# Reassigning PSUM banks in the expert stage: current token rows held in two banks, with query, score and table banks rotated to make room

A Trainium2 kernel in raw Bass, reviewed for correctness before it was run.

## The reference

~~~python
import jax, jax.numpy as jnp
from jax import lax
import numpy as np
D_MODEL = 1024
BATCH = 1
SEQ = 512
DEPTH = 1
GRID_W = 64
CTX_LEN = 256
D_CONV = 512
CONV_W = 3
D_RWKV = 512
HEAD_SIZE = 64
N_RWKV_HEADS = D_RWKV // HEAD_SIZE
D_MIX = D_CONV + D_RWKV
D_DECAY_LORA = 64
D_AAA_LORA = 64
D_GATE_LORA = 128
COL_SIZES = (D_CONV, D_CONV, D_CONV, D_RWKV, D_RWKV, D_RWKV, D_GATE_LORA, D_DECAY_LORA, D_DECAY_LORA, D_AAA_LORA, D_AAA_LORA)
COL_SPLITS = (512, 1024, 1536, 2048, 2560, 3072, 3200, 3264, 3328, 3392)
D_IN_PROJ = 3 * D_CONV + 3 * D_RWKV + D_GATE_LORA + 2 * D_DECAY_LORA + 2 * D_AAA_LORA
N_KEYS = 128
N_EXPERTS = N_KEYS * N_KEYS
PEER_HEADS = 8
PEER_TOPK = 16
D_QUERY = 256
D_HALF = D_QUERY // 2
PEER_CHUNK = 128
NORM_EPS = 1e-6
LNX_EPS = 64e-5
kernel_name = 'hybrid_conv_rwkv7_peer_dit_layer'
def _rmsnorm(x, g):
    xf = x.astype(jnp.float32)
    xf = xf * lax.rsqrt(jnp.mean(xf * xf, axis=-1, keepdims=True) + NORM_EPS)
    return xf.astype(x.dtype) * g
def _modulate(h, shift, scale):
    return h * (1 + scale) + shift
def _neighbours(z):
    pad = [(0, 0)] * (z.ndim - 2) + [(1, 1), (0, 0)]
    zp = jnp.pad(z, pad)
    return zp[..., :-2, :], zp[..., 2:, :]
def _conv3(z, w):
    prev, nxt = _neighbours(z)
    return w[0] * prev + w[1] * z + w[2] * nxt
def _token_shift(z, mu_prev, mu_next):
    prev, nxt = _neighbours(z)
    return z + mu_prev * (prev - z) + mu_next * (nxt - z)
def _wkv_scan(s0, r, w, k, v, kk, a, reverse):
    xs = tuple(jnp.moveaxis(z, 1, 0) for z in (r, w, k, v, kk, a))
    def step(s, inp):
        r_t, w_t, k_t, v_t, kk_t, a_t = inp
        sa = jnp.einsum('bhvk,bhk->bhv', s, kk_t)
        s = (s * w_t[:, :, None, :]
             - sa[..., :, None] * (kk_t * a_t)[:, :, None, :]
             + v_t[..., :, None] * k_t[:, :, None, :])
        return s, jnp.einsum('bhvk,bhk->bhv', s, r_t)
    s_fin, ys = lax.scan(step, s0, xs, reverse=reverse)
    return s_fin, jnp.moveaxis(ys, 0, 1)
def _token_mixer(h, s0_fwd, s0_bwd, on_grid, with_output, w_in, w_out, conv_w, tshift_mu,
                 decay_w0, decay_w2, iclr_a0, iclr_a2, gate_w2, k_k, k_a, r_k, lnx_g, lnx_b):
    bsz, length, _ = h.shape
    (xb, xc_gate, xc, r, k, v, g_lo, wf_lo, wb_lo, af_lo, ab_lo) = jnp.split(h @ w_in, COL_SPLITS, axis=-1)
    def heads(z):
        return z.astype(jnp.float32).reshape(bsz, length, N_RWKV_HEADS, HEAD_SIZE)
    r = _token_shift(r, tshift_mu[0, 0], tshift_mu[1, 0])
    k = _token_shift(k, tshift_mu[0, 1], tshift_mu[1, 1])
    v = _token_shift(v, tshift_mu[0, 2], tshift_mu[1, 2])
    r_h, k_h, v_h = heads(r), heads(k), heads(v)
    kk = k_h * k_k.astype(jnp.float32).reshape(N_RWKV_HEADS, HEAD_SIZE)
    kk = kk * lax.rsqrt(jnp.sum(kk * kk, axis=-1, keepdims=True) + 1e-12)
    k_a_h = k_a.astype(jnp.float32).reshape(N_RWKV_HEADS, HEAD_SIZE)
    finals, outs = [], []
    for d, (lo_w, lo_a, s0) in enumerate(((wf_lo, af_lo, s0_fwd), (wb_lo, ab_lo, s0_bwd))):
        logw = -jax.nn.softplus(-(decay_w0[d] + jnp.tanh(lo_w) @ decay_w2[d]).astype(jnp.float32)) - 0.5
        decay = heads(jnp.exp(-jnp.exp(logw)))
        a = heads(jax.nn.sigmoid(iclr_a0[d] + lo_a @ iclr_a2[d]))
        k_d = k_h * (1 + (a - 1) * k_a_h)
        s_fin, y_d = _wkv_scan(s0, r_h, decay, k_d, v_h, kk, a, reverse=(d == 1))
        finals.append(s_fin)
        outs.append(y_d)
    if not with_output:
        return None, finals[0], finals[1]
    y = outs[0] + outs[1]
    mu = jnp.mean(y, axis=-1, keepdims=True)
    var = jnp.mean(jnp.square(y - mu), axis=-1, keepdims=True)
    y = ((y - mu) * lax.rsqrt(var + LNX_EPS)).reshape(bsz, length, D_RWKV) * lnx_g + lnx_b
    bonus = jnp.sum(r_h * k_h * r_k.astype(jnp.float32), axis=-1, keepdims=True) * v_h
    y = (y + bonus.reshape(bsz, length, D_RWKV)).astype(h.dtype)
    y_rwkv = y * (jax.nn.sigmoid(g_lo) @ gate_w2)
    z = xc_gate * xc
    if on_grid:
        rows = length // GRID_W
        z = _conv3(z.reshape(bsz, rows, GRID_W, D_CONV), conv_w).reshape(bsz, length, D_CONV)
    else:
        z = _conv3(z, conv_w)
    y_conv = xb * z
    out = jnp.concatenate([y_conv, y_rwkv], axis=-1) @ w_out
    return out, finals[0], finals[1]
def _peer(h, wq, subkeys, u, v):
    bsz, length, dim = h.shape
    chunks = h.reshape(-1, PEER_CHUNK, dim)
    def chunk_fn(hc):
        q = (hc @ wq).reshape(PEER_CHUNK, PEER_HEADS, 2, D_HALF)
        s = jnp.einsum('chsd,hskd->chsk', q, subkeys)
        vals, idx = lax.top_k(s, PEER_TOPK)
        cand = vals[:, :, 0, :, None] + vals[:, :, 1, None, :]
        cand_idx = idx[:, :, 0, :, None] * N_KEYS + idx[:, :, 1, None, :]
        sc, pos = lax.top_k(cand.reshape(PEER_CHUNK, PEER_HEADS, PEER_TOPK * PEER_TOPK), PEER_TOPK)
        ex = jnp.take_along_axis(cand_idx.reshape(PEER_CHUNK, PEER_HEADS, PEER_TOPK * PEER_TOPK), pos, axis=-1)
        g = jax.nn.softmax(sc.astype(jnp.float32), axis=-1).astype(hc.dtype)
        act = jax.nn.gelu(jnp.einsum('chkd,cd->chk', u[ex], hc), approximate=False)
        return jnp.einsum('chk,chkd->cd', g * act, v[ex])
    return lax.map(chunk_fn, chunks).reshape(bsz, length, dim)
def setup_inputs(seed: int = 0) -> dict:
    key = jax.random.key(seed)
    ks = jax.random.split(key, 25)
    L, D = DEPTH, D_MODEL
    def nrm(k, shape, s):
        return jax.random.normal(k, shape, jnp.float32) * s
    return {
        'x': nrm(ks[0], (BATCH, SEQ, D), 1.0),
        'c': nrm(ks[1], (BATCH, D), 1.0),
        'ctx': nrm(ks[2], (BATCH, CTX_LEN, D), 1.0),
        'c_ctx': nrm(ks[3], (D,), 1.0),
        'w_mod': nrm(ks[4], (L, D, 6 * D), 0.5 * D ** -0.5),
        'b_mod': nrm(ks[5], (L, 6 * D), 0.01),
        'norm_gains': 1.0 + nrm(ks[6], (L, 4, D), 0.05),
        'w_in': nrm(ks[7], (L, D, D_IN_PROJ), D ** -0.5),
        'w_out': nrm(ks[8], (L, D_MIX, D), D_MIX ** -0.5),
        'conv_w': nrm(ks[9], (L, CONV_W, D_CONV), CONV_W ** -0.5),
        'tshift_mu': jax.random.uniform(ks[10], (L, 2, 3, D_RWKV), jnp.float32, 0.0, 0.5),
        'decay_w0': jax.random.uniform(ks[11], (L, 2, D_RWKV), jnp.float32, -6.0, 0.0),
        'decay_w2': nrm(ks[12], (L, 2, D_DECAY_LORA, D_RWKV), 0.5 * D_DECAY_LORA ** -0.5),
        'iclr_a0': nrm(ks[13], (L, 2, D_RWKV), 0.5),
        'iclr_a2': nrm(ks[14], (L, 2, D_AAA_LORA, D_RWKV), 0.5 * D_AAA_LORA ** -0.5),
        'gate_w2': nrm(ks[15], (L, D_GATE_LORA, D_RWKV), D_GATE_LORA ** -0.5),
        'k_k': 0.85 + nrm(ks[16], (L, D_RWKV), 0.05),
        'k_a': 1.0 + nrm(ks[17], (L, D_RWKV), 0.05),
        'r_k': nrm(ks[18], (L, N_RWKV_HEADS, HEAD_SIZE), 0.1),
        'lnx_g': 1.0 + nrm(ks[19], (L, D_RWKV), 0.05),
        'lnx_b': nrm(ks[20], (L, D_RWKV), 0.01),
        'peer_wq': nrm(ks[21], (L, D, PEER_HEADS * D_QUERY), D ** -0.5),
        'peer_subkeys': nrm(ks[22], (L, PEER_HEADS, 2, N_KEYS, D_HALF), D_HALF ** -0.5),
        'peer_u': nrm(ks[23], (L, N_EXPERTS, D), D ** -0.5),
        'peer_v': nrm(ks[24], (L, N_EXPERTS, D), D ** -0.5),
    }
def reference(x, c, ctx, c_ctx, w_mod, b_mod, norm_gains, w_in, w_out, conv_w, tshift_mu,
              decay_w0, decay_w2, iclr_a0, iclr_a2, gate_w2, k_k, k_a, r_k, lnx_g, lnx_b,
              peer_wq, peer_subkeys, peer_u, peer_v):
    bsz = x.shape[0]
    s_zero = jnp.zeros((bsz, N_RWKV_HEADS, HEAD_SIZE, HEAD_SIZE), jnp.float32)
    for l in range(DEPTH):
        last = l == DEPTH - 1
        mp = dict(w_in=w_in[l], w_out=w_out[l], conv_w=conv_w[l], tshift_mu=tshift_mu[l],
                  decay_w0=decay_w0[l], decay_w2=decay_w2[l], iclr_a0=iclr_a0[l], iclr_a2=iclr_a2[l],
                  gate_w2=gate_w2[l], k_k=k_k[l], k_a=k_a[l], r_k=r_k[l], lnx_g=lnx_g[l], lnx_b=lnx_b[l])
        ng = norm_gains[l]
        mod_lat = (jax.nn.silu(c) @ w_mod[l] + b_mod[l])[:, None, :]
        sh1, sc1, gt1, sh2, sc2, gt2 = jnp.split(mod_lat, 6, axis=-1)
        mod_ctx = jax.nn.silu(c_ctx) @ w_mod[l] + b_mod[l]
        csh1, csc1, cgt1, csh2, csc2, cgt2 = jnp.split(mod_ctx, 6, axis=-1)
        hc = _modulate(_rmsnorm(ctx, ng[0]), csh1, csc1)
        yc, st_fwd, st_bwd = _token_mixer(hc, s_zero, s_zero, False, not last, **mp)
        hx = _modulate(_rmsnorm(x, ng[0]), sh1, sc1)
        yx, _, _ = _token_mixer(hx, st_fwd, st_bwd, True, True, **mp)
        x = x + gt1 * _rmsnorm(yx, ng[1])
        if not last:
            ctx = ctx + cgt1 * _rmsnorm(yc, ng[1])
        hx = _modulate(_rmsnorm(x, ng[2]), sh2, sc2)
        x = x + gt2 * _rmsnorm(_peer(hx, peer_wq[l], peer_subkeys[l], peer_u[l], peer_v[l]), ng[3])
        if not last:
            hc = _modulate(_rmsnorm(ctx, ng[2]), csh2, csc2)
            ctx = ctx + cgt2 * _rmsnorm(_peer(hc, peer_wq[l], peer_subkeys[l], peer_u[l], peer_v[l]), ng[3])
    return x
_drawn_inputs = setup_inputs
def setup_inputs(seed=0):
    import zlib
    import numpy as np
    out = dict(_drawn_inputs(seed))
    spreads = {}
    factors = {'lnx_b': 5.396}
    for name, (base, spread) in spreads.items():
        noise = np.random.default_rng([zlib.crc32(name.encode()), seed]).standard_normal(out[name].shape)
        drawn = base * np.exp(spread * noise) if base else spread * noise
        out[name] = __import__('jax').numpy.asarray(drawn.astype(out[name].dtype))
    for name, factor in factors.items():
        out[name] = (out[name] * factor).astype(out[name].dtype)
    return out
~~~

## The kernel before

This version passed the check below.

Parts that the change does not touch are left out, as marked.

~~~python
import concourse.bass as bass
from concourse import mybir
from contextlib import ExitStack
F32 = mybir.dt.float32
U32 = mybir.dt.uint32
ALU = mybir.AluOpType
ACT = mybir.ActivationFunctionType
AX = mybir.AxisListType
P = 128
D = 1024
KT = D // P
T = 512
TC = 256
TT = T + TC
NT = T // P
NTC = TC // P
GRID = 64
DH = 64
PAIRS = 4
C = 64
NCH = TT // C
NXC = T // C
NB = 4
NORM_EPS = 1e-6
LNX_EPS = 64e-5
DECAY = 0.6065306597126334
HEADS = 8
KEYS = 128
TOPK = 16
ROWS = [(0, 1, 16), (1, 1, 8), (2, 1, 5), (3, 1, 4), (4, 1, 3), (5, 3, 2), (8, 8, 1)]
PAIR_STEPS = 40
NCAND = sum(m * w for _, m, w in ROWS)
(MP_R, MP_K, MP_V, MN_R, MN_K, MN_V, W0_F, W0_B, A0_F, A0_B, K_K, K_A, R_K, LNX_G, LNX_B,
 CV0, CV1, CV2) = range(18)
NPAR = 18
(C0_R, C0_K, C0_V, OMKA) = range(18, 22)
NPP = 22
LINKS = 14
SUB = 16
TRI = DH // SUB * (SUB * DH + SUB)
RING = 8
def layer(nc, x, c, ctx_in, c_ctx, w_mod, b_mod, norm_gains, w_in, w_out, conv_w, tshift_mu,
          decay_w0, decay_w2, iclr_a0, iclr_a2, gate_w2, k_k, k_a, r_k, lnx_g, lnx_b,
          peer_wq, peer_subkeys, peer_u, peer_v, out):
    with ExitStack() as stack:
        _layer(nc, stack, x, c, ctx_in, c_ctx, w_mod, b_mod, norm_gains, w_in, w_out, conv_w, tshift_mu,
               decay_w0, decay_w2, iclr_a0, iclr_a2, gate_w2, k_k, k_a, r_k, lnx_g, lnx_b,
               peer_wq, peer_subkeys, peer_u, peer_v, out)
def _layer(nc, stack, x, c, ctx_in, c_ctx, w_mod, b_mod, norm_gains, w_in, w_out, conv_w, tshift_mu,
           decay_w0, decay_w2, iclr_a0, iclr_a2, gate_w2, k_k, k_a, r_k, lnx_g, lnx_b,
           peer_wq, peer_subkeys, peer_u, peer_v, out):
    ARENA = 53120
    MOD = ARENA - 2048 - 7 * D
    arena = stack.enter_context(nc.sbuf_tensor("arena", [P, ARENA], F32))
    psum = [stack.enter_context(nc.psum_tensor(f"bank{i}", [P, 512], F32)) for i in range(8)]
    class Cut:
        def __init__(self, at, end=ARENA):
            self.at, self.end = at, end
        def __call__(self, *shape):
            n = 1
            for s in shape:
                n *= s
            a = arena[:, self.at:self.at + n]
            self.at += n
            assert self.at <= self.end, (self.at, self.end)
            if len(shape) == 2:
                a = a.rearrange("p (a b) -> p a b", b=shape[1])
            elif len(shape) == 3:
                a = a.rearrange("p (a b c) -> p a b c", b=shape[1], c=shape[2])
            elif len(shape) == 4:
                a = a.rearrange("p (a b c d) -> p a b c d", b=shape[1], c=shape[2], d=shape[3])
            return a
    def sem(name):
        return stack.enter_context(nc.semaphore(name))
# ... lines 75 to 82 left out
    eps = keep(4)
    silu_col = keep(KT, 2)
    yconv = keep(PAIRS, T)
    bonus = keep(PAIRS, T)
    gate = keep(PAIRS, T)
    pc_all = keep(2 * PAIRS, NCH)
    KEEP_END = keep.at
    cut = Cut(KEEP_END)
    hT = cut(KT, TT)
    wring = cut(3, KT, P)
    s3 = cut.at
    ctxn = cut(NTC, D)
    wm = cut(8, KT, 2 * P)
    prow = cut(P)
    prow2 = cut(P)
# ... lines 98 to 100 left out
    pcolA = cut(P)
    cc = cut(2, KT)
    ccs = cut(2, KT)
    ssq = cut(8)
    rstd = cut(8)
    tab = cut(KT, 2)
    assert cut.at <= ARENA - 2048
    cut = Cut(s3)
    lo_w = cut(TT)
# ... lines 110 to 135 left out
    CONV_BANKS = [(0, 2, 3), (5, 6, 7)]
# ... lines 137 to 139 left out
    CO, XO = 1, TC + 3
# ... lines 141 to 144 left out
    NBD = cut(2, NB, P)
    MBD0 = cut(2, NB, P)
    ZZ = cut(2, NB, P)
    XX = cut(2, NB, P)
    AA = cut(2, NB, P)
    ysum = cut(PAIRS, NXC, DH)
    BKTs, MBDs = [BKT0, cut(2, NB, P)], [MBD0, cut(2, NB, P)]
    LE = cut(3, 2, NB * P)
    LO = cut(3, 2, NB * P)
    QQ = cut(3, 2, NB * P)
    KVP = cut(3, 2, NB * P)
    SV = cut(3, 2, NB * P)
    RB = cut(2, P)
    TMPS = cut(2, P)
# ... lines 159 to 163 left out
    assert cut.at <= MOD
    cut = Cut(ARENA - 2048)
    msk_e = cut(2, P)
    msk_o = cut(2, P)
# ... lines 168 to 170 left out
    sub_ident = cut(SUB, SUB)
    cut = Cut(MOD, ARENA - 2048)
    wmr = cut(KT, 256)
    silb = cut(KT, P)
    rows = cut(4, D)
    g1row, sh2row, a2row, g2row = (rows[:, i, :] for i in range(4))
    cut = Cut(KEEP_END + 8192)
    H2N = cut(NT, D)
    SC = arena[:, KEEP_END:KEEP_END + (NT + 1) * 2048].rearrange("p (t h k) -> p t h k", h=2 * HEADS, k=KEYS)
    brow = arena[:, KEEP_END:KEEP_END + 7 * D]
    ysq = H2N.rearrange("p a b -> p (a b)")[:, 2048:4096].rearrange("p (a x v) -> p a x v", x=NXC, v=DH)
    assert cut.at == KEEP_END + 8192 + 4096
    h2T = cut(KT, T)
    YT = h2T.rearrange("p a b -> p (a b)").rearrange("p (i c) -> p i c", c=P)
    u_ring = cut(RING, D)
    v_ring = cut(RING, D)
    wo = u_ring
    wqA = v_ring.rearrange("p s (k n) -> p s k n", k=KT)
    square_dump5 = cut(D)
    stats5 = cut(96)
    yrw = arena[:, ARENA - 2048:].rearrange("p (a b) -> p a b", b=T)
    normed5 = arena[:, KEEP_END:KEEP_END + D]
    h2cur = arena[:, ARENA - 2048:ARENA - 1024]
    out_tile = arena[:, ARENA - 1024:]
    cut = Cut(cut.at, MOD + 6 * D)
    diag = cut(4, P)
    SCs = cut(2, 2, KEYS)
    scores_left = cut(2, KEYS)
    one_hot = cut(TOPK, NCAND)
    v16a = cut(TOPK)
    i16 = cut(2, TOPK)
    cand = cut(64)
    cand_left = cut(64)
    iot = cut(64)
    top = cut(TOPK)
    pos = cut(TOPK)
    idx = cut(4, TOPK)
    neg_largest = cut(2)
    prob = cut(TOPK)
    exp_sum = cut(2)
    softmax_w = cut(2, TOPK)
    acts = cut(2, TOPK)
    gelu_dot = cut(2, TOPK)
    expert_w = cut(2, TOPK)
    final_stats = cut(8)
    table_bank = psum[5]
    v16b = table_bank[:, 0:16]
    i16fb = table_bank[:, 16:32]
    posf = table_bank[:, 32:48]
    expert_f32 = table_bank[:, 48:64]
    cand_number = table_bank[:, 64:128]
    v16 = [v16a, v16b]
    square_dump = gate.rearrange("p a b -> p (a b)")[:, 0:512]
    wq2 = yconv.rearrange("p a b -> p (a b)").rearrange("p (s k n) -> p s k n", s=2, k=KT)
    skn = gate.rearrange("p a b -> p (a b)").rearrange("p (s n) -> p s n", n=P)
    skT = bonus.rearrange("p a b -> p (a b)").rearrange("p (s n) -> p s n", n=P)
    qT = arena[:, KEEP_END + 2048:KEEP_END + 3072].rearrange("p (s n) -> p s n", n=T)
    qB = gate.rearrange("p a b -> p (a b)")[:, 1024:1024 + 6 * P].rearrange("p (s n) -> p s n", n=3 * P)
    def v3(a):
        return a.rearrange("p (i c) -> p i c", c=P)
    bk_dram = nc.dram_tensor("bk_scratch", [2 * PAIRS, P, NCH * P], F32, kind="Internal").ap()
    kr_dram = nc.dram_tensor("kr_scratch", [2 * PAIRS, P, NCH * P], F32, kind="Internal").ap()
    vs_dram = nc.dram_tensor("vs_scratch", [PAIRS, P, NCH * P], F32, kind="Internal").ap()
    tri_dram = nc.dram_tensor("tri_scratch", [2 * 2 * NB * TRI], F32, kind="Internal").ap()
    inv_dram = nc.dram_tensor("inv_scratch", [2, 2 * NB * 8, SUB * SUB], F32, kind="Internal").ap()
# ... lines 236 to 321 left out
    queries_done = sem("queries")
    queries_moved = sem("queries_moved")
    scores_done = sem("scores")
    scores_moved = sem("scores_moved")
    late_queries = sem("late_queries")
    late_queries_moved = sem("late_queries_moved")
    late_scores_done = sem("late_scores")
    late_scores_moved = sem("late_scores_moved")
    iota_made = sem("iota_made")
    scores_staged = sem("scores_staged")
# ... lines 332 to 346 left out
    passed = sem("waits_passed")
    block = stack.enter_context(nc.Block())
    x_v = x[0].rearrange("(t p) d -> t p d", p=P)
    ctx_v = ctx_in[0].rearrange("(t p) d -> t p d", p=P)
    wmod_v = w_mod[0].rearrange("(p k) n -> p k n", k=KT)
    win_v = w_in[0].rearrange("(k p) n -> p k n", p=P)
    def credit(engine, semaphore, n):
# ... lines 354 to 358 left out
    ORDER = [[0, 1, 2], [0, 2, 1]]
    ITEMS = [[0, 1, 2, 3], [3, 2, 1, 0]]
    FP = {"bkT": 1, "vT": 2, "kv": 3, "ge": 4, "go": 5, "nT": 6}
    FS = {"bkT": 1, "vT": 2, "m": 3}
    FV = {"kv": 1, "ge": 2, "go": 3}
    BP = {"a0": 1, "z0": 2, "a1": 3, "t0": 4, "x1": 5, "q": 6}
    BS = {"x0": 1, "q": 2}
    BV = {"z": 1, "x": 2, "a0": 3, "z0": 4, "a1": 5, "x1": 6}
    NFP, NFS, NFV, NBP, NBS, NBV = (len(t) for t in (FP, FS, FV, BP, BS, BV))
    SUB_STEPS = 2 * (SUB - 2) + 2
    NBLK = 3 * PAIRS
    def bcast(m, rows, cols):
        w = cols.stop - cols.start
        return m[rows, cols].unsqueeze(1).broadcast_to([rows.stop - rows.start, NB, w])
    MOD_BLOCKS = [[0], [1], [2, 3]]
    LOW, HIGH, ALL = slice(0, DH), slice(DH, P), slice(0, P)
# ... lines 375 to 503 left out
    def pool4(pool):
# ... lines 505 to 512 left out
        pool.wait_ge(n_zeroed, 6)
        nc.gpsimd.tensor_copy(silb, silu_col[:, :, 0:1].broadcast_to([P, KT, P])).then_inc(silu_spread, 1)
        S = slice(0, 8 * 2 * NB)
        inv, tri = sub_inv[S, 0], sub[S]
# ... lines 517 to 539 left out
    def scalar4(act):
# ... lines 541 to 563 left out
        def front_copies(p, b):
            n = 3 * p + b
            for d in range(2):
                act.wait_ge(front_products[d], NFP * n + FP["bkT"])
                if n >= 2:
                    act.wait_ge(back_products[d], NBP * (n - 2) + BP["q"])
                nc.scalar.activation(BKTs[n % 2][:, d], v3(W1[d][:, :]), ACT.Identity).then_inc(front_scalar[d], 1)
                act.wait_ge(front_products[d], NFP * n + FP["vT"])
                if p:
                    act.wait_ge(state_read[d], 12 * (p - 1) + 4 * b + 4)
                    act.wait_ge(state_written[d], 11 * (p - 1) + min(4 * b + 4, 11))
                nc.scalar.activation(v3(SV[:, b, d]), v3(W2[d][:, :]), ACT.Identity).then_inc(front_scalar[d], 1)
        def front_turned(p, b):
            n = 3 * p + b
            for d in range(1, -1, -1):
                act.wait_ge(front_products[d], NFP * n + FP["nT"])
                nc.scalar.activation(MBDs[n % 2][:, d], v3(W2[d][:, :]), ACT.Identity).then_inc(front_scalar[d], 1)
        def front(p, b):
            front_copies(p, b)
            front_turned(p, b)
        def do(p, b, nxt, chain):
# ... lines 585 to 597 left out
            for d in range(2):
                act.wait_ge(back_products[d], NBP * n + BP["t0"])
                nc.scalar.activation(XX[:, d], v3(W2[d][:, :]), ACT.Identity).then_inc(back_scalar[d], 1)
            if chain:
                chain_copies(chain, 2, 1)
# ... lines 603 to 606 left out
            for d in range(2):
                act.wait_ge(back_products[d], NBP * n + BP["q"])
                if p:
                    act.wait_ge(chunk_applied[d], 12 * (p - 1) + 4 * b + 4)
                nc.scalar.activation(v3(QQ[:, b, d]), v3(W2[d][:, :]), ACT.Identity).then_inc(back_scalar[d], 1)
            if chain:
                chain_copies(chain, 3, 1)
# ... lines 614 to 618 left out
    def vector4(dve):
        def split(cp, cb, i):
# ... lines 621 to 625 left out
            for d in range(2):
# ... lines 627 to 630 left out
                nc.vector.scalar_tensor_tensor(TMPS[:, d], v3(SV[:, cb, d])[:, ci], pc_all[:, 2 * cp + d, c:c + 1],
                                               v3(KVP[:, cb, d])[:, ci], ALU.mult, ALU.add).then_inc(state_decayed[d], 1)
        def advance(cp, cb, i):
            if (cb, i) == (2, 3):
# ... lines 635 to 654 left out
        def even_products(p, b):
            n = 3 * p + b
            BKT = BKTs[n % 2]
            for d in range(2):
# ... lines 659 to 667 left out
                nc.vector.tensor_tensor(BKT[LOW, d, :, DH:P], g[LOW, :, DH:P], bcast(msk_e[:, d], LOW, slice(DH, P)), ALU.mult)
                nc.vector.tensor_tensor(v3(LE[:, b, d])[HIGH], g[HIGH], bcast(msk_e[:, d], HIGH, ALL), ALU.mult).then_inc(front_vector[d], 1)
        def masked_odd(p, b):
            n = 3 * p + b
            BKT = BKTs[n % 2]
# ... lines 673 to 690 left out
        def do(p, b, nxt, chain):
# ... lines 692 to 708 left out
            for d in range(2):
                dve.wait_ge(back_products[d], NBP * n + BP["a0"])
                nc.vector.tensor_tensor(AA[:, d], v3(W1[d][:, :]), bcast(lvl[:, d, 0], ALL, ALL), ALU.mult).then_inc(back_vector[d], 1)
            if chain:
                advance(*chain, 1)
            for d in range(2):
                dve.wait_ge(back_products[d], NBP * n + BP["z0"])
                nc.vector.tensor_tensor(ZZ[:, d], v3(W2[d][:, :]), ZZ[:, d], ALU.add).then_inc(back_vector[d], 1)
            if chain:
                split(*chain, 2)
            for d in range(2):
                dve.wait_ge(back_products[d], NBP * n + BP["a1"])
                nc.vector.tensor_tensor(AA[:, d], v3(W1[d][:, :]), bcast(lvl[:, d, 1], ALL, ALL), ALU.mult).then_inc(back_vector[d], 1)
            if chain:
                advance(*chain, 2)
            for d in range(2):
                dve.wait_ge(back_products[d], NBP * n + BP["x1"])
                nc.vector.tensor_tensor(XX[:, d], v3(W1[d][:, :]), XX[:, d], ALU.add).then_inc(back_vector[d], 1)
            if chain:
                split(*chain, 3)
# ... lines 729 to 737 left out
    def tensor4(pe):
        def read_state(cp, cb, i):
            for d in range(2):
                ci = ITEMS[d][i]
                if i == 0:
                    pe.wait_ge(reads_loaded[d], 32 * (3 * cp + cb) + 32)
                if not (cb == 0 and i == 0):
                    pe.wait_ge(state_written[d], 11 * cp + 4 * cb + i)
                yc = 8 * cp + max(4 * (cb - 1) + i, 0)
                if yc:
                    pe.wait_ge(y_from_state[d], yc)
                if cp or cb or i:
                    pe.wait_ge(state_read_split[d], 12 * cp + 4 * cb + i)
                nc.tensor.matmul(C1[d][:, 0:DH], v3(LE[:, cb, d])[:, ci], v3(SV[:, cb, d])[:, ci, 0:DH], start=True, stop=True)
                nc.tensor.matmul(C1[d][:, DH:P], v3(LO[:, cb, d])[:, ci], v3(SV[:, cb, d])[:, ci, DH:P], start=True,
                                 stop=True).then_inc(state_read[d], 1)
        def apply_chunk(cp, cb, i):
            for d in range(2):
# ... lines 756 to 762 left out
                if cp or cb or i:
                    pe.wait_ge(state_written[d], 11 * cp + 4 * cb + i)
                nc.tensor.matmul(C2[d][:, 0:P], v3(QQ[:, cb, d])[:, ci], RB[:, d], start=True, stop=True).then_inc(chunk_applied[d], 1)
        def mod_row(p, j):
            if p == 0 and j == 0:
                pe.wait_ge(silu_spread, 1)
            if p or j >= 2:
# ... lines 770 to 777 left out
            pe.wait_ge(wmod_row_weights, 64 * p + 16 * j + 16)
            for k in range(KT):
                m = nc.tensor.matmul(C1[j % 2][:, P:P + 256], silb[:, k, :], wmr[:, k, :], start=k == 0, stop=k == KT - 1)
            m.then_inc(modulation_rows, 1)
        def four(f, s):
# ... lines 783 to 796 left out
        def key_values(p, b):
            n = 3 * p + b
            BKT = BKTs[n % 2]
            for d in range(2):
                pe.wait_ge(front_scalar[d], NFS * n + FS["vT"])
                four(lambda i: nc.tensor.matmul(W1[d][:, P * i:P * i + P], BKT[:, d, i], v3(SV[:, b, d])[:, i],
                                                start=True, stop=True), front_products[d])
                if n == 0 and d == 0:
                    pe.wait_ge(n_zeroed, 6)
                four(lambda i: nc.tensor.matmul(W2[d][:, P * i:P * i + P], BKs[:, d, i], KRx[:, d, i, 0],
# ... lines 807 to 823 left out
        def do(p, b, nxt, chain):
            n = 3 * p + b
            MBD, BKT = MBDs[n % 2], BKTs[n % 2]
# ... lines 827 to 878 left out
            for d in range(2):
                pe.wait_ge(back_vector[d], NBV * n + BV["x1"])
                four(lambda i: nc.tensor.matmul(W2[d][:, P * i:P * i + P], XX[:, d, i], BKT[:, d, i],
                                                start=True, stop=True), back_products[d])
            if chain:
                apply_chunk(*chain, 3)
        def tail():
            for i in range(NB):
                read_state(PAIRS - 1, 2, i)
                apply_chunk(PAIRS - 1, 2, i)
        steps4(front, do, tail)
    wout_v = w_out[0].rearrange("(k p) n -> p k n", p=P)
    wq_v = peer_wq[0].rearrange("(k p) n -> p k n", p=P)
    skey_v = peer_subkeys[0].rearrange("h s k d -> k (h s) d")
    HS = 2 * HEADS
    def sync5(sp):
        sp.wait_ge(y_summed, PAIRS)
        for i in range(2):
            sp.dma_start(wo[:, 4 * i:4 * i + 4], wout_v[:, 4 * i:4 * i + 4]).then_inc(wout_loaded[i], 16)
        sp.dma_start(brow[:, 0:4 * D], b_mod[0, 2 * D:6 * D].unsqueeze(0).broadcast_to([P, 4 * D])).then_inc(rows_loaded, 16)
        sp.dma_start(brow[:, 4 * D:7 * D], norm_gains[0, 1:4].rearrange("g d -> (g d)").unsqueeze(0)
                     .broadcast_to([P, 3 * D])).then_inc(rows_loaded, 16)
        for i in range(8):
            sp.dma_start(wqA[:, i], wq_v[:, :, P * i:P * i + P]).then_inc(wq_half_loaded[i // 4], 16)
        sp.wait_ge(y_gated, 2 * PAIRS)
        sp.dma_start(skn, skey_v).then_inc(subkeys_loaded, 16)
        for i in range(8, HS):
            if i % 4 == 0:
                sp.wait_ge(queries_done, i // 4 - 1)
            sp.dma_start(wqA[:, i % 8], wq_v[:, :, P * i:P * i + P]).then_inc(wq_half_loaded[i // 4 % 2], 16)
        sp.wait_ge(mixer_output, NT)
        for i in range(HS):
            if i >= 2:
                sp.wait_ge(late_queries, i - 1)
            sp.dma_start(wq2[:, i % 2], wq_v[:, :, P * i:P * i + P]).then_inc(wq_loaded[i % 2], 16)
    def pool5(pool):
        pool.wait_ge(y_summed, PAIRS)
        nc.gpsimd.memset(YT, 0.0).then_inc(y_transpose_zeroed, 1)
    def scalar5(act):
# ... lines 918 to 922 left out
        for p in range(PAIRS):
            for b in range(2):
                act.wait_ge(y_transposed, 2 * p + b + 1)
                bank = v3(psum[4 + (2 * p + b) % 4][:, :])
                for rows, cols in ((LOW, slice(DH, P)), (HIGH, slice(0, DH))):
                    o = yrw[rows, p, 256 * b:256 * b + 256].rearrange("p (i c) -> p i c", c=DH)
                    i = nc.scalar.activation(o, bank[rows, :, cols], ACT.Identity, bias=par[rows, p, LNX_B:LNX_B + 1],
                                             scale=par[rows, p, LNX_G:LNX_G + 1])
                i.then_inc(y_affine, 1)
# ... lines 932 to 935 left out
        def columns(t):
            for h in range(2):
                act.wait_ge(h2_transposed, 2 * t + h + 1)
                nc.scalar.activation(h2T[:, 4 * h:4 * h + 4, P * t:P * t + P], v3(psum[2 * t + h][:, :]),
                                     ACT.Identity).then_inc(h2_columns, 1)
        for t in range(NT):
# ... lines 942 to 947 left out
            if t >= 1:
                columns(t - 1)
            act.wait_ge(norm1_vector, 5 * t + 1)
            put(nc.scalar.activation(stats5[:, 80 + t:81 + t], stats5[:, 76 + t:77 + t], ACT.Sqrt, bias=eps[:, 0:1], scale=1.0 / D))
            act.wait_ge(norm1_vector, 5 * t + 4)
            act.wait_ge(norm1_scalar, n[0])
            put(nc.scalar.activation(square_dump5, xn[:, t, :], ACT.Square, accum_out=stats5[:, 84 + t:85 + t]))
            act.wait_ge(norm1_scalar, n[0])
            put(nc.scalar.activation(stats5[:, 88 + t:89 + t], stats5[:, 84 + t:85 + t], ACT.Sqrt, bias=eps[:, 0:1], scale=1.0 / D))
        act.wait_ge(rows_finished, 5)
        for b in range(4):
            act.wait_ge(subkeys_transposed, b + 1)
            nc.scalar.activation(skT[:, 4 * b:4 * b + 4], v3(psum[b][:, :]), ACT.Identity).then_inc(subkeys_moved, 1)
        for b in range(4):
            act.wait_ge(queries_done, b + 1)
            nc.scalar.activation(qT[:, b % 2], psum[4 - 2 * (b % 2)][:, :], ACT.Identity).then_inc(queries_moved, 1)
            act.wait_ge(scores_done, b + 1)
            nc.scalar.activation(SC[:, 0, 4 * b:4 * b + 4], v3(psum[b % 2][:, :]), ACT.Identity).then_inc(scores_moved, 1)
            if b == 0:
                act.wait_ge(scores_moved, 1)
                act.wait_ge(h2_rows, 2 * NT)
                for h in range(2):
                    nc.scalar.activation(SCs[:, h], SC[:, 0, 2 * h:2 * h + 2, :], ACT.Identity).then_inc(scores_staged, 1)
            if b == 1:
                nc.scalar.activation(h2cur, H2N[:, 0, :], ACT.Identity).then_inc(h2_current, 1)
                act.wait_ge(experts_chosen, 1)
                nc.scalar.activation(prob, top, ACT.Exp, bias=neg_largest[:, 0:1], accum_out=exp_sum[:, 0:1]).then_inc(probabilities_raised, 1)
        columns(NT - 1)
    def vector5(dve):
        n = [0]
        def put(i):
            n[0] += 1
            i.then_inc(head_norm_vector, 1)
# ... lines 981 to 1030 left out
    def tensor5(pe):
        def project_out(t, ks):
            for k in ks:
                a = (yconv if k < PAIRS else yrw)[:, k % PAIRS, P * t:P * t + P]
                for h in range(2):
                    m = nc.tensor.matmul(psum[2 * t + h][:, :], a, wo[:, k, 512 * h:512 * h + 512],
                                         start=k == 0, stop=k == KT - 1)
            return m
        for d in range(2):
            pe.wait_ge(back_vector[d], NBV * NBLK)
# ... lines 1041 to 1059 left out
        pe.wait_ge(wout_loaded[1], 16)
        pe.wait_ge(y_gated, 2 * PAIRS)
        for t in range(NT):
            project_out(t, range(4 if t < 2 else 0, KT)).then_inc(mixer_output, 1)
            if t:
                columns(t - 1)
        pe.wait_ge(subkeys_loaded, 16)
        pe.wait_ge(h2_columns, 4)
        for b in range(4):
            for i in range(4):
                m = nc.tensor.transpose(psum[b][:, P * i:P * i + P], skn[:, 4 * b + i], ident)
            m.then_inc(subkeys_transposed, 1)
        def queries(b):
            pe.wait_ge(wq_half_loaded[b % 2], 64 * (b // 2 + 1))
            if b >= 2:
                pe.wait_ge(queries_moved, b - 1)
            elif b:
                pe.wait_ge(subkeys_moved, 3)
            else:
                pe.wait_ge(h2_columns, 6)
            for i in range(4):
                for k in range(KT):
                    m = nc.tensor.matmul(psum[4 - 2 * (b % 2)][:, P * i:P * i + P], wqA[:, 4 * (b % 2) + i, k, :], h2T[:, k, 0:P],
                                         start=k == 0, stop=k == KT - 1)
            m.then_inc(queries_done, 1)
        def scores(b):
            pe.wait_ge(subkeys_moved, 4)
            pe.wait_ge(queries_moved, b + 1)
            if b >= 2:
                pe.wait_ge(scores_moved, b - 1)
            for i in range(4):
                m = nc.tensor.matmul(psum[b % 2][:, P * i:P * i + P], qT[:, b % 2, P * i:P * i + P], skT[:, 4 * b + i],
                                     start=True, stop=True)
            m.then_inc(scores_done, 1)
        for b in range(4):
            queries(b)
            scores(b)
        columns(NT - 1)
    PO = [psum[6], psum[7]]
    NSL = TOPK
    out_v = out[0].rearrange("(t p) d -> t p d", p=P)
    def tiles6(engine, body, tail):
        body(0, True)
        with engine.Fori(1, NT) as t:
            body(t, False)
        tail()
    def sync6(sp):
# ... lines 1107 to 1110 left out
    def pool6(pool):
# ... lines 1112 to 1114 left out
        def gather(kind, g, hi, j, first):
            ring, table, sems, used = [(u_ring, peer_u[0], u_rows, dots), (v_ring, peer_v[0], v_rows, experts_added)][kind]
            if not (first and hi == 0 and j < RING):
                pool.wait_ge(used, NSL * g + j + 1 - RING)
            apart(pool)
# ... lines 1120 to 1122 left out
        def body(t, first):
            for h in range(HEADS):
                g = t * HEADS + h
                pool.wait_ge(experts_chosen, g + 1)
                for j in range(NSL):
                    gather(0, g, h, j, first)
                    if h:
                        if first and h == 1 and j == 0:
                            pool.wait_ge(queries_done, 4)
                        gather(1, g - 1, h - 1, j, first)
# ... lines 1133 to 1138 left out
    def scalar6(act):
        def stage_scores(t, h):
            g = t * HEADS + h
            nc.scalar.activation(SCs[:, h % 2], SC[:, t, 2 * h:2 * h + 2, :], ACT.Identity).then_inc(scores_staged, 1)
        def diags(g, hp):
            for j in range(NSL):
                if not (isinstance(g, int) and g == 0 and j < 4):
                    act.wait_ge(experts_added, NSL * g + j - 3)
                nc.scalar.activation(diag[:, j % 4], ident, ACT.Identity, scale=expert_w[:, hp % 2, j:j + 1]).then_inc(weight_diagonals, 1)
        def exps(g):
            act.wait_ge(experts_chosen, g + 1)
            act.wait_ge(probabilities, 2 * g)
            nc.scalar.activation(prob, top, ACT.Exp, bias=neg_largest[:, 0:1], accum_out=exp_sum[:, 0:1]).then_inc(probabilities_raised, 1)
        def finish(t):
            act.wait_ge(experts_added, NSL * HEADS * (t + 1))
            act.wait_ge(final_vector, 4 * t + 4)
            nc.scalar.activation(square_dump[:, 0:512], PO[0][:, :], ACT.Square, accum_out=final_stats[:, 0:1]).then_inc(final_scalar, 1)
            act.wait_ge(final_scalar, 3 * t + 1)
            nc.scalar.activation(square_dump[:, 0:512], PO[1][:, :], ACT.Square, accum_out=final_stats[:, 1:2]).then_inc(final_scalar, 1)
            act.wait_ge(final_vector, 4 * t + 5)
            nc.scalar.activation(final_stats[:, 3:4], final_stats[:, 2:3], ACT.Sqrt, bias=eps[:, 0:1], scale=1.0 / D).then_inc(final_scalar, 1)
        def late_scores(h):
            for a in range(2):
                act.wait_ge(late_queries, 2 * h + a + 1)
                nc.scalar.activation(qB[:, a], psum[2 + a][:, 0:3 * P], ACT.Identity).then_inc(late_queries_moved, 1)
            for a in range(2):
                act.wait_ge(late_scores_done, 2 * h + a + 1)
                nc.scalar.activation(SC[:, 1:NT, 2 * h + a, :], v3(psum[a][:, 0:3 * P]), ACT.Identity).then_inc(late_scores_moved, 1)
        def body(t, first):
            for h in range(HEADS):
                g = t * HEADS + h
                if h == 0 and not first:
                    act.wait_ge(dots, NSL * g)
                    nc.scalar.activation(h2cur, H2N[:, t, :], ACT.Identity).then_inc(h2_current, 1)
                if first:
                    late_scores(h)
                    if h == HEADS - 2:
                        act.wait_ge(late_scores_moved, 4)
                act.wait_ge(experts_chosen, g + 1)
                if h < HEADS - 2:
                    stage_scores(t, h + 2)
                else:
                    stage_scores(t + 1, h + 2 - HEADS)
                if h or not first:
# ... lines 1183 to 1186 left out
                nc.scalar.activation(gelu_dot[:, h % 2], acts[:, h % 2], ACT.Gelu).then_inc(gelus, 1)
                if h == 0 and not first:
                    finish(t - 1)
        def tail():
# ... lines 1191 to 1195 left out
    def vector6(dve):
        NL = LINKS
# ... lines 1198 to 1336 left out
        def body(t, first):
            for h in range(HEADS):
# ... lines 1339 to 1343 left out
                for j in range(NSL):
# ... lines 1345 to 1347 left out
                    dve.wait_ge(u_rows[j % RING], 32 * g + 16 * (j // RING) + 16)
                    nc.vector.tensor_tensor_reduce(u_ring[:, j % RING, :], u_ring[:, j % RING, :], h2cur, 1.0, 0.0, ALU.mult, ALU.add,
                                                   acts[:, h % 2, j:j + 1]).then_inc(dots, 1)
                dve.wait_ge(gelus, g + 1)
                if h >= 2 or not first:
                    dve.wait_ge(weight_diagonals, NSL * (g - 1))
                nc.vector.tensor_tensor(expert_w[:, h % 2], gelu_dot[:, h % 2], softmax_w[:, h % 2], ALU.mult).then_inc(expert_weights, 1)
                if h == 0 and not first:
                    finish(t - 1)
        tiles6(dve, body, lambda: finish(NT - 1))
    def tensor6(pe):
        def experts(g, hp, first):
            for j in range(NSL):
                pe.wait_ge(weight_diagonals, NSL * g + j + 1)
                pe.wait_ge(v_rows[j % RING], 32 * g + 16 * (j // RING) + 16)
                for h in range(2):
                    m = nc.tensor.matmul(PO[h][:, :], diag[:, j % 4], v_ring[:, j % RING, 512 * h:512 * h + 512],
                                         start=hp == 0 and j == 0, stop=hp == HEADS - 1 and j == NSL - 1)
                m.then_inc(experts_added, 1)
        def late_scores(h):
            for a in range(2):
                i = 2 * h + a
                pe.wait_ge(wq_loaded[a], 16 * h + 16)
                if h:
                    pe.wait_ge(late_queries_moved, i - 1)
                for k in range(KT):
                    m = nc.tensor.matmul(psum[2 + a][:, 0:3 * P], wq2[:, a, k, :], h2T[:, k, P:T], start=k == 0, stop=k == KT - 1)
                m.then_inc(late_queries, 1)
            for a in range(2):
                i = 2 * h + a
                pe.wait_ge(late_queries_moved, i + 1)
                if h:
                    pe.wait_ge(late_scores_moved, i - 1)
                else:
                    pe.wait_ge(scores_moved, 4)
                for t in range(3):
                    m = nc.tensor.matmul(psum[a][:, P * t:P * t + P], qB[:, a, P * t:P * t + P], skT[:, i],
                                         start=True, stop=True)
                m.then_inc(late_scores_done, 1)
        pe.wait_ge(h2_columns, 2 * NT)
        def body(t, first):
            for h in range(HEADS):
                g = t * HEADS + h
                if first:
                    late_scores(h)
                if h:
                    if h == 1 and not first:
                        pe.wait_ge(final_vector, 4 * t + 4)
                    experts(g - 1, h - 1, first)
                elif not first:
                    experts(g - 1, HEADS - 1, False)
        tiles6(pe, body, lambda: experts(NT * HEADS - 1, HEADS - 1, False))
# ... lines 1400 to 1403 left out
    def _(sp):
        sp.dma_start(cc[:, 0, :], c[0].rearrange("(p k) -> p k", k=KT)).then_inc(cond_loaded, 16)
        sp.dma_start(cc[:, 1, :], c_ctx.rearrange("(p k) -> p k", k=KT)).then_inc(cond_loaded, 16)
        for i in range(8):
            sp.dma_start(wm[:, i], wmod_v[:, :, 256 * i:256 * i + 256]).then_inc(wmod_loaded[i // 2], 16)
# ... lines 1409 to 1498 left out
    def _(act):
# ... lines 1500 to 1502 left out
        for i in range(NTC + NT):
            if i < NTC:
                act.wait_ge(context_loaded, 16 * NTC)
                src = ctxn[:, i, :]
            else:
                act.wait_ge(latents_loaded[(i - NTC) // 2], 32)
                src = xn[:, i - NTC, :]
# ... lines 1510 to 1518 left out
        for t in range(NTC + NT):
            which = 1 if t < NTC else 0
            act.wait_ge(rows_transposed, 2 * t + 1)
            for k in range(4):
# ... lines 1523 to 1534 left out
        def pair(p, first):
            def aux(d, which):
                act.wait_ge(aux_products, 7 * p + [[1, 2], [4, 6]][d][which])
                if which == 0 and (d or not first):
                    act.wait_ge(decay_sums, 2 * p + d)
                if which == 1 and not first:
# ... lines 1541 to 1599 left out
    def _(dve):
# ... lines 1601 to 1722 left out
        with dve.Fori(0, PAIRS // 2) as qq:
            for e in range(2):
# ... lines 1725 to 1729 left out
                dve.wait_ge(projections_made, 3 * q + 3 * PAIRS + 5)
                nc.vector.tensor_tensor(t2[:, 0:T], conv_in[e], psum[banks[1]][:, 0:T], ALU.mult).then_inc(conv_steps, 1)
                dve.wait_ge(conv_steps, 4 * q + 9)
                nc.vector.tensor_scalar(cs[:, 0:T], t2[:, 0:T], pp[:, CV1:CV1 + 1], None, ALU.mult).then_inc(conv_steps, 1)
# ... lines 1734 to 1741 left out
                dve.wait_ge(projections_made, 3 * q + 3 * PAIRS + 6)
                nc.vector.tensor_tensor(yconv[:, q, :], psum[banks[2]][:, 0:T], cs[:, 0:T], ALU.mult).then_inc(stage3_vector_done, 1)
        for stage in later_stages["vector"]:
            stage(dve)
# ... lines 1746 to 1835 left out
_INS = ['x', 'c', 'ctx', 'c_ctx', 'w_mod', 'b_mod', 'norm_gains', 'w_in', 'w_out', 'conv_w', 'tshift_mu',
        'decay_w0', 'decay_w2', 'iclr_a0', 'iclr_a2', 'gate_w2', 'k_k', 'k_a', 'r_k', 'lnx_g', 'lnx_b',
        'peer_wq', 'peer_subkeys', 'peer_u', 'peer_v']
_OUTS = [((1, 512, 1024), 'float32')]
def kernel(**inputs):
# ... lines 1841 to 1846 left out
    for name in _INS:
# ... lines 1848 to 1851 left out
        args.append(nc.dram_tensor(f"in_{name}_dram", a.shape, _mybir.dt.from_np(a.dtype), kind="ExternalInput").ap())
    for i, (shape, dtype) in enumerate(_OUTS):
        dt = _mybir.dt.from_np(_np.dtype(dtype))
        args.append(nc.dram_tensor(f"out_{i}_dram", shape, dt, kind="ExternalOutput").ap())
# ... lines 1856 to 1860 left out
~~~

## The change

The eight PSUM banks become one tensor, so that `h2cur`, the 1024-wide token rows of the current tile, can lie across banks 4 and 5 instead of in SBUF. The dot products on the Vector engine then take one operand from SBUF and one from PSUM. To free those banks, the lookup table moves to bank 3, and the query and score products of the first tile and of the later tiles rotate through banks 0, 1 and 2. The waits are rewritten so that each product waits for the evacuation of the bank it is about to use.

~~~diff
--- before.py
+++ after.py
@@ -51,9 +51,10 @@
            peer_wq, peer_subkeys, peer_u, peer_v, out):
     ARENA = 53120
     MOD = ARENA - 2048 - 7 * D
     arena = stack.enter_context(nc.sbuf_tensor("arena", [P, ARENA], F32))
-    psum = [stack.enter_context(nc.psum_tensor(f"bank{i}", [P, 512], F32)) for i in range(8)]
+    psum_all = stack.enter_context(nc.psum_tensor("banks", [P, 8 * 512], F32))
+    psum = [psum_all[:, 512 * i:512 * i + 512] for i in range(8)]
     class Cut:
         def __init__(self, at, end=ARENA):
             self.at, self.end = at, end
         def __call__(self, *shape):
@@ -189,9 +190,9 @@
     square_dump5 = cut(D)
     stats5 = cut(96)
     yrw = arena[:, ARENA - 2048:].rearrange("p (a b) -> p a b", b=T)
     normed5 = arena[:, KEEP_END:KEEP_END + D]
-    h2cur = arena[:, ARENA - 2048:ARENA - 1024]
+    h2cur = psum_all[:, 4 * 512:6 * 512]
     out_tile = arena[:, ARENA - 1024:]
     cut = Cut(cut.at, MOD + 6 * D)
     diag = cut(4, P)
     SCs = cut(2, 2, KEYS)
@@ -212,9 +213,9 @@
     acts = cut(2, TOPK)
     gelu_dot = cut(2, TOPK)
     expert_w = cut(2, TOPK)
     final_stats = cut(8)
-    table_bank = psum[5]
+    table_bank = psum[3]
     v16b = table_bank[:, 0:16]
     i16fb = table_bank[:, 16:32]
     posf = table_bank[:, 32:48]
     expert_f32 = table_bank[:, 48:64]
@@ -890,8 +891,11 @@
     wout_v = w_out[0].rearrange("(k p) n -> p k n", p=P)
     wq_v = peer_wq[0].rearrange("(k p) n -> p k n", p=P)
     skey_v = peer_subkeys[0].rearrange("h s k d -> k (h s) d")
     HS = 2 * HEADS
+    QUERY_BANKS, SCORE_BANKS = [2, 1, 0, 2], [0, 2, 1, 0]
+    def late_banks(h):
+        return [(4 * h + m) % 3 for m in (0, 1)], [(4 * h + m) % 3 for m in (2, 3)]
     def sync5(sp):
         sp.wait_ge(y_summed, PAIRS)
         for i in range(2):
             sp.dma_start(wo[:, 4 * i:4 * i + 4], wout_v[:, 4 * i:4 * i + 4]).then_inc(wout_loaded[i], 16)
@@ -959,11 +963,11 @@
             act.wait_ge(subkeys_transposed, b + 1)
             nc.scalar.activation(skT[:, 4 * b:4 * b + 4], v3(psum[b][:, :]), ACT.Identity).then_inc(subkeys_moved, 1)
         for b in range(4):
             act.wait_ge(queries_done, b + 1)
-            nc.scalar.activation(qT[:, b % 2], psum[4 - 2 * (b % 2)][:, :], ACT.Identity).then_inc(queries_moved, 1)
+            nc.scalar.activation(qT[:, b % 2], psum[QUERY_BANKS[b]][:, :], ACT.Identity).then_inc(queries_moved, 1)
             act.wait_ge(scores_done, b + 1)
-            nc.scalar.activation(SC[:, 0, 4 * b:4 * b + 4], v3(psum[b % 2][:, :]), ACT.Identity).then_inc(scores_moved, 1)
+            nc.scalar.activation(SC[:, 0, 4 * b:4 * b + 4], v3(psum[SCORE_BANKS[b]][:, :]), ACT.Identity).then_inc(scores_moved, 1)
             if b == 0:
                 act.wait_ge(scores_moved, 1)
                 act.wait_ge(h2_rows, 2 * NT)
                 for h in range(2):
@@ -1071,25 +1075,23 @@
             m.then_inc(subkeys_transposed, 1)
         def queries(b):
             pe.wait_ge(wq_half_loaded[b % 2], 64 * (b // 2 + 1))
             if b >= 2:
-                pe.wait_ge(queries_moved, b - 1)
+                pe.wait_ge(scores_moved, b - 1)
             elif b:
                 pe.wait_ge(subkeys_moved, 3)
             else:
                 pe.wait_ge(h2_columns, 6)
             for i in range(4):
                 for k in range(KT):
-                    m = nc.tensor.matmul(psum[4 - 2 * (b % 2)][:, P * i:P * i + P], wqA[:, 4 * (b % 2) + i, k, :], h2T[:, k, 0:P],
+                    m = nc.tensor.matmul(psum[QUERY_BANKS[b]][:, P * i:P * i + P], wqA[:, 4 * (b % 2) + i, k, :], h2T[:, k, 0:P],
                                          start=k == 0, stop=k == KT - 1)
             m.then_inc(queries_done, 1)
         def scores(b):
             pe.wait_ge(subkeys_moved, 4)
             pe.wait_ge(queries_moved, b + 1)
-            if b >= 2:
-                pe.wait_ge(scores_moved, b - 1)
             for i in range(4):
-                m = nc.tensor.matmul(psum[b % 2][:, P * i:P * i + P], qT[:, b % 2, P * i:P * i + P], skT[:, 4 * b + i],
+                m = nc.tensor.matmul(psum[SCORE_BANKS[b]][:, P * i:P * i + P], qT[:, b % 2, P * i:P * i + P], skT[:, 4 * b + i],
                                      start=True, stop=True)
             m.then_inc(scores_done, 1)
         for b in range(4):
             queries(b)
@@ -1157,14 +1159,15 @@
             nc.scalar.activation(square_dump[:, 0:512], PO[1][:, :], ACT.Square, accum_out=final_stats[:, 1:2]).then_inc(final_scalar, 1)
             act.wait_ge(final_vector, 4 * t + 5)
             nc.scalar.activation(final_stats[:, 3:4], final_stats[:, 2:3], ACT.Sqrt, bias=eps[:, 0:1], scale=1.0 / D).then_inc(final_scalar, 1)
         def late_scores(h):
+            query_banks, score_banks = late_banks(h)
             for a in range(2):
                 act.wait_ge(late_queries, 2 * h + a + 1)
-                nc.scalar.activation(qB[:, a], psum[2 + a][:, 0:3 * P], ACT.Identity).then_inc(late_queries_moved, 1)
+                nc.scalar.activation(qB[:, a], psum[query_banks[a]][:, 0:3 * P], ACT.Identity).then_inc(late_queries_moved, 1)
             for a in range(2):
                 act.wait_ge(late_scores_done, 2 * h + a + 1)
-                nc.scalar.activation(SC[:, 1:NT, 2 * h + a, :], v3(psum[a][:, 0:3 * P]), ACT.Identity).then_inc(late_scores_moved, 1)
+                nc.scalar.activation(SC[:, 1:NT, 2 * h + a, :], v3(psum[score_banks[a]][:, 0:3 * P]), ACT.Identity).then_inc(late_scores_moved, 1)
         def body(t, first):
             for h in range(HEADS):
                 g = t * HEADS + h
                 if h == 0 and not first:
@@ -1364,25 +1367,29 @@
                     m = nc.tensor.matmul(PO[h][:, :], diag[:, j % 4], v_ring[:, j % RING, 512 * h:512 * h + 512],
                                          start=hp == 0 and j == 0, stop=hp == HEADS - 1 and j == NSL - 1)
                 m.then_inc(experts_added, 1)
         def late_scores(h):
+            query_banks, score_banks = late_banks(h)
             for a in range(2):
                 i = 2 * h + a
                 pe.wait_ge(wq_loaded[a], 16 * h + 16)
                 if h:
-                    pe.wait_ge(late_queries_moved, i - 1)
+                    if a == 0:
+                        pe.wait_ge(late_queries_moved, 2 * h)
+                    else:
+                        pe.wait_ge(late_scores_moved, 2 * h - 1)
+                else:
+                    pe.wait_ge(scores_moved, 4)
                 for k in range(KT):
-                    m = nc.tensor.matmul(psum[2 + a][:, 0:3 * P], wq2[:, a, k, :], h2T[:, k, P:T], start=k == 0, stop=k == KT - 1)
+                    m = nc.tensor.matmul(psum[query_banks[a]][:, 0:3 * P], wq2[:, a, k, :], h2T[:, k, P:T], start=k == 0, stop=k == KT - 1)
                 m.then_inc(late_queries, 1)
             for a in range(2):
                 i = 2 * h + a
                 pe.wait_ge(late_queries_moved, i + 1)
-                if h:
-                    pe.wait_ge(late_scores_moved, i - 1)
-                else:
-                    pe.wait_ge(scores_moved, 4)
+                if h and a == 0:
+                    pe.wait_ge(late_scores_moved, 2 * h)
                 for t in range(3):
-                    m = nc.tensor.matmul(psum[a][:, P * t:P * t + P], qB[:, a, P * t:P * t + P], skT[:, i],
+                    m = nc.tensor.matmul(psum[score_banks[a]][:, P * t:P * t + P], qB[:, a, P * t:P * t + P], skT[:, i],
                                          start=True, stop=True)
                 m.then_inc(late_scores_done, 1)
         pe.wait_ge(h2_columns, 2 * NT)
         def body(t, first):
~~~

## The check

The check is the build for the chip, then a run in the instruction-level simulator with its race detector on. The run must end, and the outputs must be finite and agree with the reference within bounds. The ways it can end:

A. it passes
B. a data race: two accesses to the same memory (SBUF, PSUM or DRAM) that nothing orders, a PSUM bank conflict among them
C. a semaphore race: a wait that different increments can meet, or an increment or clear that is not ordered with a wait and can change what the wait sees
D. deadlock or hang: instructions wait on each other for ever, whether the build finds the cycle, the simulator stops, or the run times out
E. NaN or inf turns up in an output or on the way
F. wrong values: finite, but they differ from the reference by more than the check allows
G. a read of memory that was never written or still holds another tile's data, or an access out of bounds
H. the build refuses the kernel: no space, an operand or instruction that the hardware rules do not allow, or a check of the builder such as low-precision accumulation
I. the chip stops the program with an error

## The review, before the run

**First-tile queries and scores (highest risk).** The PE transposes the subkeys into `psum[b]` for b = 0..3. ACT empties them in order into `skT`, counting `subkeys_moved`. The queries now use banks [2, 1, 0, 2] and the scores [0, 2, 1, 0]. Each reuse needs an evacuation behind it:

- queries(0), bank 2: the previous content is subkey group 2, so it needs `subkeys_moved` >= 3. The code takes the last branch, `pe.wait_ge(h2_columns, 6)`. That wait was right for bank 4, which `columns(2)` had used. It says nothing about bank 2.
- queries(1), bank 1: waits `subkeys_moved` 3 and needs 2. Safe.
- scores(0), bank 0: waits `subkeys_moved` 4. Safe.
- scores(1), bank 2: waits `queries_moved` 2. Safe.
- queries(2), bank 0: waits `scores_moved` 1. Safe.
- scores(2), bank 1: waits `queries_moved` 3. Safe.
- queries(3), bank 2: waits `scores_moved` 2. Safe.
- scores(3), bank 0: waits `queries_moved` 4. Safe.

Nothing else closes the gap at queries(0). Before it the PE has waited only for `subkeys_loaded`, `h2_columns` 4, `wq_half_loaded[0]` 64 and `h2_columns` 6. ACT raises `h2_columns` to 5 and 6 in `columns(2)`, at the start of its t = 3 pass. It then does the t = 3 norm work, waits `rows_finished` 5, and moves groups 0 and 1 before it reads bank 2.

The query weights of the first half are requested at the start of `sync5`, so they are probably present. The PE can therefore write queries(0) over bank 2 long before ACT reads `psum[2]` into `skT[:, 8:12]`. No semaphore orders the write and the read. If the run went on, subkey groups 8 to 11 would hold query products.

**Table bank 3.** Its previous contents are subkey group 3, emptied at `subkeys_moved` 4. Table writes after `scores_staged` are safe, since ACT stages after all four moves. The write into `cand_number` is not shown. If it waits only for `iota_made`, it is a second exposure of the same kind.

**`h2cur` in banks 4 and 5.** The earlier contents are the `columns(2)` transposes, which ACT itself reads. `h2_columns` 6, then queries, then `queries_done` order that read before ACT's write at b == 1. Later tiles rewrite after `act.wait_ge(dots, NSL * g)`. `columns(3)` and `PO` use banks 6 and 7. `tensor_tensor_reduce` has only one PSUM tensor input, which the Trainium skill's PSUM page allows. Its advanced-details page also allows one instruction to read several banks.

**Late queries and scores.** With u = 4h + m, bank u % 3 was last used by u - 3.

- m = 0 needs `late_queries_moved` 2h, and that is waited.
- m = 1 needs `late_scores_moved` 2h - 1, and that is waited.
- m = 2 needs `late_scores_moved` 2h, and that is waited at a == 0.
- m = 3 needs `late_queries_moved` 2h + 1, and 2h + 2 is waited.
- h = 0 waits `scores_moved` 4, which covers banks 0, 1 and 2.

`qB` and `qT` are rewritten only after the matching scores are done.

**Deadlock.** queries(2) needs `scores_moved` 1, which ACT gives without needing a later PE step. The late waits point only at earlier uses. No cycle is visible.

**Build and shapes.** A [128, 4096] fp32 PSUM tensor is exactly 16 KiB per partition. Each slice is one bank, and each matmul output stays inside one. Writes are fp32.

**Numerics.** Apart from the overwritten bank, the arithmetic is unchanged.

The least trust belongs to the `else` branch in `queries(b)`: `pe.wait_ge(h2_columns, 6)` now guards bank 2. Waiting there for `subkeys_moved` 3 would close it.

A 5%, B 86%, C 1%, D 1%, E 1%, F 3%, G 1%, H 2%, I 0%.

Forecast: B.

## The result

The version failed with a data race.

~~~text
PsumBankConflict: PSUM bank conflict (core 0): Activation READ(banks) and the earlier PE WRITE(banks) both use PSUM bank 2, partitions 0-31, and nothing orders them: the earlier instruction is PE instruction #2204 and engine Activation is only synchronized with PE instructions through #2174. Two engines may not access one 2048-byte PSUM bank within the same 32-partition quadrant at the same time, reads included and whether or not their bytes overlap (here partitions 0-127 on PE and 0-127 on Activation): the bank is one single-ported RAM per partition and the hardware does not arbitrate. On trn2 the NEFF runs to completion and NRT reports TRAINIUM_NC_ERROR_TYPE_PSUM_COLLISION (NRT_EXEC_COMPLETED_WITH_ERR, code 1004), a colliding read can return corrupted data and a colliding Activation or DVE write is mostly dropped; measured for every pairing of a PE write, an Activation read or write and a DVE read or write in one block, clean across quadrants and across banks. Order the two with a semaphore wait, or put them on different banks. (neuron-cc's scheduler fences such pairs, in a pass concourse does not run; Tile serializes the accesses to each PSUM bank.)
Prior Instruction I-14099 :  PE Matmult out=[dt.float32@banks_set+1408:[[4096, 128], [1, 128]]] in=[dt.float32@arena_set+23666:[[53120, 128], [1, 128]], dt.float32@arena_set+38642:[[53120, 128], [1, 128]]] start_tensor_calc=False stop_tensor_calc=False tile_size=(128, 128) tile_position=(0, 0) 
Current Instruction I-5549 : ACT Activation wait:S[subkeys_transposed]>=3 out=[dt.float32@arena_set+7698:[[53120, 128], [1, 512]]] in=[dt.float32@banks_set+1024:[[4096, 128], [1, 512]], 0, 1, 0] func=ActivationFunctionType.Identity  update:S[subkeys_moved]++1
~~~

## The repair

A later version passed the same check. Against the failing version:

~~~diff
--- before.py
+++ after.py
@@ -886,19 +886,19 @@
         def tail():
             for i in range(NB):
                 read_state(PAIRS - 1, 2, i)
                 apply_chunk(PAIRS - 1, 2, i)
         steps4(front, do, tail)
     wout_v = w_out[0].rearrange("(k p) n -> p k n", p=P)
     wq_v = peer_wq[0].rearrange("(k p) n -> p k n", p=P)
     skey_v = peer_subkeys[0].rearrange("h s k d -> k (h s) d")
     HS = 2 * HEADS
-    QUERY_BANKS, SCORE_BANKS = [2, 1, 0, 2], [0, 2, 1, 0]
+    QUERY_BANKS, SCORE_BANKS = [0, 2, 1, 0], [1, 0, 2, 1]
     def late_banks(h):
         return [(4 * h + m) % 3 for m in (0, 1)], [(4 * h + m) % 3 for m in (2, 3)]
     def sync5(sp):
         sp.wait_ge(y_summed, PAIRS)
         for i in range(2):
             sp.dma_start(wo[:, 4 * i:4 * i + 4], wout_v[:, 4 * i:4 * i + 4]).then_inc(wout_loaded[i], 16)
         sp.dma_start(brow[:, 0:4 * D], b_mod[0, 2 * D:6 * D].unsqueeze(0).broadcast_to([P, 4 * D])).then_inc(rows_loaded, 16)
         sp.dma_start(brow[:, 4 * D:7 * D], norm_gains[0, 1:4].rearrange("g d -> (g d)").unsqueeze(0)
                      .broadcast_to([P, 3 * D])).then_inc(rows_loaded, 16)
@@ -1075,18 +1075,19 @@
             m.then_inc(subkeys_transposed, 1)
         def queries(b):
             pe.wait_ge(wq_half_loaded[b % 2], 64 * (b // 2 + 1))
             if b >= 2:
                 pe.wait_ge(scores_moved, b - 1)
             elif b:
                 pe.wait_ge(subkeys_moved, 3)
             else:
                 pe.wait_ge(h2_columns, 6)
+                pe.wait_ge(subkeys_moved, 1)
             for i in range(4):
                 for k in range(KT):
                     m = nc.tensor.matmul(psum[QUERY_BANKS[b]][:, P * i:P * i + P], wqA[:, 4 * (b % 2) + i, k, :], h2T[:, k, 0:P],
                                          start=k == 0, stop=k == KT - 1)
             m.then_inc(queries_done, 1)
         def scores(b):
             pe.wait_ge(subkeys_moved, 4)
             pe.wait_ge(queries_moved, b + 1)
             for i in range(4):
~~~

## Which parts matter

Each of these was run through the same check:

- only the part of the repair at lines 895 to 895 (from `QUERY_BANKS, SCORE_BANKS = [2, 1, 0, 2], [0, 2, 1, 0]`) of the failing version: failed with a data race, as before
- only the part of the repair at lines 1084 to 1084 (from `for i in range(4):`) of the failing version: failed with a data race ("PsumBankConflict: PSUM bank conflict (core 0): PE WRITE(banks) and the earlier Activation READ(banks) both use PSUM bank 2, partitions 0-31, and nothing orders them: the earlier instruction is Activation instruction #584 and engine PE is only synchronized with Activation instructions through #582. Two engines may not access one 2048-byte PSUM bank within the same 32-partition quadrant at the same time, reads included and whether or not their bytes overlap (here partitions 0-127 on Activation and 0-127 on PE): the bank is one single-ported RAM per partiti")

## Why

The change puts the first query product into bank 2, but the wait in front of it was written for bank 4. In the failing version `QUERY_BANKS[0]` is 2, while the `else` branch of `queries(b)` still reads `pe.wait_ge(h2_columns, 6)`. Before the change, `psum[4 - 2 * (b % 2)]` put queries(0) into bank 4. `columns(2)` reads that bank on ACT and brings `h2_columns` to 6, so the wait matched. Bank 2 holds the transposes of subkey group 2, and `subkeys_moved` 3 is the first count that reports that they have been read.

Order of events:

1. The PE transposes subkey groups 0 to 3 into banks 0 to 3.
2. `h2_columns` 6 is met by `columns(2)`. ACT issues that before its last norm steps, before `rows_finished` 5 and before any subkey move.
3. The PE runs queries(0) into bank 2 while ACT has yet to reach its b == 2 move.

The tool message identifies both sides.

- **The read.** ACT reads `banks_set+1024`, which is 2 × 512 and so bank 2. It waits for `subkeys_transposed` >= 3 and raises `subkeys_moved`. This is the move of group 2 into `skT[:, 8:12]`.
- **The write.** The PE writes `banks_set+1408` = 1024 + 384, so i = 3. Its operands lie 38642 − 23666 = 14976 words apart. From the layout, `v_ring` starts 12288 after `h2T`, so the distance is 12288 + 1024i + 128k − 512k. With i = 3 this gives k = 1, which agrees with start and stop both False.
- **The numbering.** If PE #2174 ends group 2, four transposes follow as #2175 to #2178. Queries(0) then begins at #2179, and i = 3, k = 1 is #2204, the number reported.

The repair has two halves, and the runs show that neither is enough alone.

- **Bank lists only** (`[0, 2, 1, 0], [1, 0, 2, 1]`): failed with a data race. Its message is not printed. By the code, queries(0) then overwrites bank 0, whose subkey group 0 is no better guarded by `h2_columns` 6.
- **Added wait only** (`pe.wait_ge(subkeys_moved, 1)`): failed on bank 2. The PE was synchronized through Activation #582 and the read was #584. That fits three consecutive moves: #582 for group 0, #583 for group 1, #584 for group 2.

Together they cure the fault. Queries(0) uses bank 0, the first of the subkey banks that ACT empties, and waits for exactly that move. The rest of the shifted rotation is covered by waits already there:

- scores(0), bank 1: `subkeys_moved` 4.
- queries(1), bank 2: `subkeys_moved` 3.
- scores(1), bank 0: `queries_moved` 2.
- queries(2), bank 1: `scores_moved` 1.
- scores(2), bank 2: `queries_moved` 3.
- queries(3), bank 0: `scores_moved` 2.
- scores(3), bank 1: `queries_moved` 4.

This is real order between the last reader and the next writer, not a silenced check. Keeping the failing version's banks and waiting for `subkeys_moved` 3 in the `else` branch should also order the pair, with a longer stall on the PE (not run).

The single `banks` tensor, `h2cur` in banks 4 and 5, `table_bank` in bank 3, `late_banks` and the late waits are not at fault. They stand unchanged in the version that passes. The evidence does not show which bank the lists-only run failed on, nor what output values the race would have produced.

## On a chip

It could do harm. The Trainium skill's page on PSUM reports that a TensorE write and a ScalarE read overlapping in one bank and quadrant raise `PSUM_COLLISION` (status 1004), mostly with wrong data in the read. By the code, even without an exact overlap, a query product written before ACT reads bank 2 would put query values into `skT[:, 8:12]` in place of subkeys.

## The review in hindsight

The review was right, and the tool named the same pair. The deciding step was to list, for each use of a bank in the new order, what the bank held before and which count shows that content was read. For queries(0) that gave "the previous content is subkey group 2, so it needs `subkeys_moved` >= 3", against a branch that waits only for `h2_columns` 6. It then checked that no earlier PE wait closed the gap, and that ACT raises `h2_columns` to 6 before any subkey move.

The same method cleared the other seven uses and the late rotation, and the repaired version leaves those waits as they were. The suggested cure, `subkeys_moved` 3 on the failing version's banks, was not run. The repair instead moves queries(0) to bank 0, so that waiting for one move suffices. The conditional suspicion about the table in bank 3 rested on lines left out; the passing version keeps `table_bank = psum[3]`.

## What to carry to other kernels

When a change renumbers PSUM banks, list for every use the bank's previous content, its last reader and the wait that proves that read finished; include the first use, whose previous content comes from an earlier phase. A wait left unchanged was chosen for the old bank and may say nothing about the new one. A bank choice and its wait belong together: here the new banks alone failed, and the new wait alone failed.
